# A change to a kernel

A Trainium2 kernel in Tile. Each change is traced through the code before it is run; then its result is given, and at the end why.

## The inputs

From the reference program:

~~~python
D_MODEL = 1024
BATCH = 1
SEQ = 1024
DEPTH = 1
CHUNK = 64
Q_BLOCK = 128
SB_HEADS = 8
SB_HEAD_DIM = 64
SB_WIDTH = SB_HEADS * SB_HEAD_DIM
HG_HEADS = 4
HG_HEAD_DIM = 128
HG_WIDTH = HG_HEADS * HG_HEAD_DIM
N_BRANCH = 2
D_FF = 4 * D_MODEL
IN_COLS = 3 * SB_WIDTH + 4 * HG_WIDTH + N_BRANCH * D_MODEL
EPS = 1e-6
kernel_name = "hybrid_stickbreak_hgrn2_gated_merge"
_drawn_inputs = setup_inputs
def setup_inputs(seed: int = 0) -> dict:
    key = jax.random.key(seed)
    ks = jax.random.split(key, 14)
    f32 = jnp.float32
    def nrm(k, shape, fan_in):
        return jax.random.normal(k, shape, f32) * (fan_in ** -0.5)
    return {
        "x": jax.random.normal(ks[0], (BATCH, SEQ, D_MODEL), f32),
        "norm1_g": 1.0 + 0.05 * jax.random.normal(ks[1], (DEPTH, D_MODEL), f32),
        "w_in": nrm(ks[2], (DEPTH, D_MODEL, IN_COLS), D_MODEL),
        "b_gate": 0.05 * jax.random.normal(ks[3], (DEPTH, N_BRANCH * D_MODEL), f32),
        "lb_logits": 0.5 * jax.random.normal(ks[4], (DEPTH + 1, HG_WIDTH), f32),
        "hg_norm_g": 1.0 + 0.05 * jax.random.normal(ks[5], (DEPTH, HG_WIDTH), f32),
        "w_o_sb": nrm(ks[6], (DEPTH, SB_WIDTH, D_MODEL), SB_WIDTH),
        "w_o_hg": nrm(ks[7], (DEPTH, HG_WIDTH, D_MODEL), HG_WIDTH),
        "w_out": nrm(ks[8], (DEPTH, D_MODEL, D_MODEL), D_MODEL),
        "norm2_g": 1.0 + 0.05 * jax.random.normal(ks[9], (DEPTH, D_MODEL), f32),
        "w_ff1": nrm(ks[10], (DEPTH, D_MODEL, D_FF), D_MODEL),
        "w_ff2": nrm(ks[11], (DEPTH, D_FF, D_MODEL), D_FF),
        "final_g": 1.0 + 0.05 * jax.random.normal(ks[12], (D_MODEL,), f32),
    }
def setup_inputs(seed=0):
    import zlib
    import numpy as np
    out = dict(_drawn_inputs(seed))
    spreads = {}
    factors = {'b_gate': 6.422, 'lb_logits': 2.921, 'hg_norm_g': 3.533}
    for name, (base, spread) in spreads.items():
        noise = np.random.default_rng([zlib.crc32(name.encode()), seed]).standard_normal(out[name].shape)
        drawn = base * np.exp(spread * noise) if base else spread * noise
        out[name] = __import__('jax').numpy.asarray(drawn.astype(out[name].dtype))
    for name, factor in factors.items():
        out[name] = (out[name] * factor).astype(out[name].dtype)
    return out
~~~

## The kernel

This version passes the check below. Parts that the changes do not touch are left out, as marked.

~~~python
from collections import deque
from contextlib import ExitStack
import concourse.bass as bass
import concourse.tile as tile
from concourse import mybir
from concourse._compat import with_exitstack
from concourse.masks import make_identity
F32 = mybir.dt.float32
F32R = mybir.dt.float32r
I32 = mybir.dt.int32
U8 = mybir.dt.uint8
AF = mybir.ActivationFunctionType
ALU = mybir.AluOpType
AX = mybir.AxisListType
PSUM = bass.MemoryType.PSUM
NOSYNC = mybir.DependencyInfo(mybir.DependencyClass.NoSync, mybir.DependencyReason.DATA)
P = 128
T = 1024
D = 1024
NT = T // P
KT = D // P
SBW = 512
HGW = 512
NHS = 8
DHS = 64
NHG = 4
FF = 4096
NG = FF // 512
EPS = 1e-6
C_Q, C_K, C_V = 0, 512, 1024
C_F, C_I, C_QH, C_GH = 1536, 2048, 2560, 3072
C_GA, C_GB = 3584, 4608
# ... lines 33 to 50 left out
):
    nc = tc.nc
    X = x[0]
    OUT = out[0]
    W_IN, W_OSB, W_OHG, W_OUT = w_in[0], w_o_sb[0], w_o_hg[0], w_out[0]
    W_F1, W_F2 = w_ff1[0], w_ff2[0]
    N_FULL, N_HALF = 40, 10
    AHEAD = 2
    cpool = ctx.enter_context(tc.tile_pool(name="consts", bufs=1))
    small = ctx.enter_context(tc.tile_pool(name="small", bufs=2))
    spool = ctx.enter_context(tc.tile_pool(name="slots", bufs=N_FULL))
    hpool = ctx.enter_context(tc.tile_pool(name="halves", bufs=N_HALF))
    wpool = ctx.enter_context(tc.tile_pool(name="wts", bufs=2))
    psum = ctx.enter_context(tc.tile_pool(name="psum", bufs=8, space=PSUM))
    def slot(name, dt=F32):
        return spool.tile([P, 1024], dt, tag="s", name=name)
    def slot_n(name, n, dt=F32):
        if n <= 512:
            return hpool.tile([P, 512], dt, tag="h", name=name)
        return slot(name, dt)
    def bank(name):
        return psum.tile([P, 512], F32, tag="p", name=name)
    class Lane:
        def __init__(self):
            self.ends = []
            self.last = None
            self.gates = ()
    lanes = {"main": Lane(), "fill": Lane()}
    cur = ["main"]
    def after(ins, earlier):
        if earlier is not None and earlier.ins is not ins.ins:
            tc.add_manual_dep(ins.ins, earlier.ins.name, NOSYNC, reason="issue order")
        return ins
    def open_block(name):
        cur[0] = name
        lane = lanes[name]
        lane.gates = (lane.last,)
        if name == "main":
            lane.ends.append(lane.last)
        else:
            ends = lanes["main"].ends
            lane.gates += tuple(ends[-AHEAD : len(ends) - AHEAD + 1])
    def pe(ins):
        lane = lanes[cur[0]]
        for g in lane.gates:
            after(ins, g)
        lane.last = ins
        return ins
    def matmul(*a, **k):
        return pe(nc.tensor.matmul(*a, **k))
    def transpose(dst, src):
        return pe(nc.tensor.transpose(dst, src, ident))
    last_load = [None]
    def load(dst, src):
        last_load[0] = after(nc.sync.dma_start(dst, src), last_load[0])
    def hi_copy(dst, src):
        nc.scalar.copy(dst, src)
    def lo_sub(dst, src, hi):
        nc.vector.tensor_tensor(out=dst, in0=src, in1=hi.bitcast(F32), op=ALU.subtract)
    def hi_lo(h, l, src):
        hi_copy(h, src)
        lo_sub(l, src, h)
    def mul(out, a, b):
        nc.vector.tensor_tensor(out=out, in0=a, in1=b, op=ALU.mult)
    def halves():
        return ((i, slice(i * 512, (i + 1) * 512)) for i in range(2))
    ident = cpool.tile([P, P], F32, tag="ident", name="ident")
    make_identity(nc, ident)
    expo = cpool.tile([P, NT], F32, tag="expo", name="expo")
    nc.gpsimd.memset(expo, -0.5)
    xt = []
    for tb in range(4):
# ... lines 123 to 125 left out
    NPR = 44
# ... lines 127 to 135 left out
    ):
        load(prow[r0 : r0 + n, :], src.rearrange("(a b) -> a b", b=P))
        r0 += n
    pt = bank("ppar")
    pe(nc.tensor.transpose(pt[:, :NPR], prow, ident[:NPR, :NPR]))
    prm = cpool.tile([P, NPR], F32, tag="prm", name="prm")
    nc.vector.tensor_copy(prm, pt[:, :NPR])
    G1, G2, BG, LB0, LB1, HGN = 0, 8, 16, 32, 36, 40
    lb = cpool.tile([P, 4], F32, tag="lb", name="lb")
    oml = cpool.tile([P, 4], F32, tag="oml", name="oml")
    lmx = small.tile([P, 4], F32, tag="lmx", name="lmx")
    le = small.tile([P, 8], F32, tag="le", name="le")
# ... lines 148 to 157 left out
    nc.scalar.activation(le, le, AF.Exp)
    nc.vector.tensor_tensor(out=lmx, in0=le[:, 0:4], in1=le[:, 4:8], op=ALU.add)
    nc.vector.reciprocal(lmx, lmx)
    mul(lb, le[:, 0:4], lmx)
    nc.vector.tensor_scalar(
        out=oml, in0=lb, scalar1=-1.0, scalar2=1.0, op0=ALU.mult, op1=ALU.add
    )
    def inv_rms(ssq, n, inv, name):
        y = small.tile([P, n], F32, tag=f"rs_y{n}", name=f"{name}_y", bufs=4)
        nc.gpsimd.tensor_scalar(
            out=ssq, in0=ssq, scalar1=inv, scalar2=EPS, op0=ALU.mult, op1=ALU.add
        )
        nc.gpsimd.tensor_tensor(out=y, in0=ssq, in1=expo[:, :n], op=ALU.pow)
        return y
    last_evac = [None]
    def token_rstd(src, name):
        scr = slot(f"{name}_scr")
        ssq = small.tile([P, 1], F32, tag="ssq1", name=f"{name}_ss", bufs=4)
        after(nc.scalar.activation(scr, src, AF.Square, accum_out=ssq), last_evac[0])
        return inv_rms(ssq, 1, 1.0 / D, name)
    class Acts:
        def __init__(self, name):
            self.name = name
            self.t = {}
        def make(self, half, kp):
            self.t[half, kp] = (
                slot(f"{self.name}h{half}{kp}", F32R),
                slot(f"{self.name}l{half}{kp}", F32R),
            )
            return self.t[half, kp]
        def mov(self, kt, half):
            h, l = self.t[half, kt // 2]
            c = (kt % 2) * 512
            return h[:, c : c + 512], l[:, c : c + 512]
        def stat(self, kt, tb):
            h, l = self.t[tb // 4, kt // 2]
            c = (kt % 2) * 512 + (tb % 4) * P
            return h[:, c : c + P], l[:, c : c + P]
    def norm_transpose(acts, half, src, gain0, name, lane):
        for kp in range(KT // 2):
            hi, lo = acts.make(half, kp)
            for j, cs in halves():
                kt = 2 * kp + j
                pb = bank(f"{name}t{half}{kt}")
                open_block(lane)
                for b in range(4):
# ... lines 204 to 218 left out
    class Quads:
        def __init__(self):
            self.raw, self.hl, self.s1 = {}, {}, []
        @staticmethod
        def part(t, pr, n):
            return t.rearrange("p (k t) -> p k t", k=2)[:, :, pr * P : (pr + n) * P]
        def fill(self, pr, src, name):
            for kp in range(KT // 2):
                if pr == 0:
                    for q in range(2):
                        self.raw[q, kp] = slot(f"{name}q{q}{kp}")
                pb = bank(f"{name}t{pr}{kp}")
                open_block("fill")
                for q in range(2):
                    for j in range(2):
                        kt, b = 2 * kp + j, 2 * q + j
                        transpose(
                            pb[:, b * P : (b + 1) * P],
                            src[2 * pr + q][:, kt * P : (kt + 1) * P],
                        )
                for q in range(2):
                    last_evac[0] = nc.scalar.copy(
                        self.part(self.raw[q, kp], pr, 1),
                        pb[:, q * 256 : (q + 1) * 256].rearrange("p (k t) -> p k t", k=2),
                    )
        def split(self, i, kp, src, pr=0, n=4):
            if (i, kp) not in self.hl:
                self.hl[i, kp] = tuple(slot(f"sq{n_}{i}{kp}", F32R) for n_ in "hl")
            h, l = (self.part(t, pr, n) for t in self.hl[i, kp])
            hi_lo(h, l, self.part(src, pr, n))
        def plain(self, i, pr, n):
            for kp in range(2):
                self.split(i, kp, self.raw[0, kp + 2 * (i - 1)], pr, n)
        def sums(self, pr, n, first=True, then=True):
            r = self.raw
            def tt(out, a, b, op):
                nc.vector.tensor_tensor(
                    out=self.part(out, pr, n),
                    in0=self.part(a, pr, n),
                    in1=self.part(b, pr, n),
                    op=op,
                )
            for kp in range(2):
                if pr == 0 and first:
                    self.s1.append(slot(f"sq1{kp}"))
                if first:
                    tt(self.s1[kp], r[1, kp], r[1, kp + 2], ALU.add)
                    tt(r[1, kp], r[0, kp], r[1, kp], ALU.subtract)
                    tt(r[0, kp], self.s1[kp], r[0, kp], ALU.subtract)
            for kp in range(2):
                if then:
                    tt(r[0, kp + 2], r[0, kp + 2], r[0, kp], ALU.subtract)
        def sum_form(self, i):
            r = self.raw
            src = {
                6: (r[0, 0], r[0, 1]),
                5: self.s1,
                7: (r[1, 0], r[1, 1]),
                4: (r[1, 2], r[1, 3]),
                3: (r[0, 2], r[0, 3]),
            }[i]
            for kp in range(2):
                self.split(i, kp, src[kp])
        def form(self, i, k, c0=0, n=512):
            h, l = self.hl[i, k // 2]
            c = (k % 2) * 512 + c0
            return h[:, c : c + n], l[:, c : c + n]
    class Unit:
        def __init__(self, name, pieces, wide=False):
            self.name = name
            self.pieces = pieces
            self.wide = wide
            self.raw = None
            self.hl = None
        def load(self):
            if self.raw is not None:
                return
            self.raw = []
            for i, dmas in enumerate(self.pieces):
                r = wpool.tile([P, 1024], F32, tag="raw", name=f"{self.name}r{i}")
                for lo_c, n, src in dmas:
                    kt = src.shape[1]
                    dst = r.rearrange("p (k c) -> p k c", k=kt)
                    load(dst[:, :, lo_c : lo_c + n], src)
                self.raw.append(r)
        def split(self):
            if self.hl is not None:
                return
            self.load()
            self.hl = []
            for i, r in enumerate(self.raw):
                if self.wide:
                    h = slot(f"{self.name}h{i}", F32R)
                    l = slot(f"{self.name}l{i}", F32R)
                else:
                    h = wpool.tile([P, 1024], F32R, tag="whi", name=f"{self.name}h{i}")
                    l = wpool.tile([P, 1024], F32R, tag="wlo", name=f"{self.name}l{i}")
                hi_lo(h, l, r)
                self.hl.append((h, l))
    def cols_unit(name, parts):
        dmas, c = [], 0
        for mat, c0, n in parts:
            dmas.append((c, n, mat[:, c0 : c0 + n].rearrange("(k p) c -> p k c", p=P)))
            c += n
        return Unit(name, [dmas])
    class Stream:
        def __init__(self):
            self.jobs = []
            self.pos = 0
            self.gen = None
        def add(self, units, body):
            self.jobs.append((units, body))
            return len(self.jobs)
        def _start(self):
            units, body = self.jobs[self.pos]
            for u in units:
                u.split()
            if self.pos > 0:
                self.prefetch()
            self.gen = body()
        def prefetch(self):
            nxt = []
            for us, _ in self.jobs[self.pos + 1 :]:
                nxt += [u for u in us if u.hl is None]
                if len(nxt) >= 2:
                    break
            if nxt:
                nxt[0].split()
            if len(nxt) > 1:
                nxt[1].load()
        def step(self):
            if self.gen is None:
                if self.pos >= len(self.jobs):
                    return False
                self._start()
            open_block("fill")
            if next(self.gen, StopIteration) is StopIteration:
                self.gen = None
                self.pos += 1
            return True
        def advance(self, n, upto):
            for _ in range(n):
                if self.pos >= upto or not self.step():
                    return
        def finish(self, upto):
            while self.pos < upto:
                if not self.step():
                    return
    st = Stream()
    def three(ps, wh, wl, xh, xl, first, last, goes_on=False):
        matmul(ps, wh, xh, start=first, stop=False, skip_group_check=goes_on)
        matmul(ps, wh, xl, start=False, stop=False, skip_group_check=goes_on)
        matmul(ps, wl, xh, start=False, stop=last, skip_group_check=goes_on)
    def proj_half(ps, hl, mov, nk, half, wcol=lambda k: k * P):
        wh, wl = hl
        for kt in range(nk):
            c = wcol(kt)
            xh, xl = mov(kt, half)
            three(ps, wh[:, c : c + P], wl[:, c : c + P], xh, xl, kt == 0, kt == nk - 1)
            if kt % 2 == 1:
                yield
    def proj_jobs(group, acts):
        def body():
            for half in range(2):
                for name, unit, ep in group:
                    ps = bank(f"{name}_{half}")
                    yield from proj_half(ps, unit.hl[0], acts.mov, KT, half)
                    ep(ps, half)
        return st.add([u for _, u, _ in group], body)
    def token_steps(name, unit, acts, tbs, epilogue):
        for tb in tbs:
            ps = bank(f"{name}_{tb}")[:, 0:256]
            for kt in range(KT):
                sh, sl = acts.stat(kt, tb)
                wh, wl = unit.hl[kt // 4]
                cs = slice((kt % 4) * 256, (kt % 4 + 1) * 256)
                three(ps, sh, sl, wh[:, cs], wl[:, cs], kt == 0, kt == KT - 1)
                if kt == 3:
                    yield
            epilogue(ps, tb)
            yield
    def wide_unit(name, mat, c0):
        return Unit(
            name,
            [
                [
                    (
                        0,
                        256,
                        mat[k * 512 : (k + 1) * 512, c0 : c0 + 256].rearrange(
                            "(k p) c -> p k c", p=P
                        ),
                    )
                ]
                for k in range(2)
            ],
            wide=True,
        )
    xn = Acts("xn")
    def norm1_half(half):
        for b in range(4):
            t = xt[4 * half + b]
            r = token_rstd(t, f"n1_{half}{b}")
            nc.vector.tensor_scalar(out=t, in0=t, scalar1=r, scalar2=None, op0=ALU.mult)
        yield
        yield from norm_transpose(xn, half, xt, G1, "xn", "main")
    vt, qk, osb = {}, {}, {}
    def v_epilogue(quad):
        def ep(ps, tb):
            if tb % 2 == 0:
                vt[quad, tb // 2] = slot(f"V{quad}_{tb // 2}", F32R)
            V = vt[quad, tb // 2].rearrange("p (t h s d) -> p t h s d", t=2, h=4, s=2)
            src = ps.rearrange("p (h d) -> p h d", h=4)
            hi_lo(V[:, tb % 2, :, 0, :], V[:, tb % 2, :, 1, :], src)
        return ep
    def v_stat(h, tb):
        c = ((tb % 2) * 4 + h % 4) * P
        return vt[h // 4, tb // 2][:, c : c + P]
    def qk_epilogue(h):
        def ep(ps, half):
            if half == 0:
                qk[h] = tuple(slot(f"{n}{h}", F32R) for n in ("QH", "QL", "KS"))
            QH, QL, KS = qk[h]
            cs = slice(half * 512, (half + 1) * 512)
            hi_copy(KS[0:64, cs], ps[64:128])
            hi_copy(QH[0:64, cs], ps[0:64])
            lo_sub(KS[64:128, cs], ps[64:128], KS[0:64, cs])
            lo_sub(QL[0:64, cs], ps[0:64], QH[0:64, cs])
            for Q in (QH, QL):
                nc.gpsimd.dma_start(Q[64:128, cs].bitcast(F32), Q[0:64, cs].bitcast(F32))
        return ep
    def v_unit(quad):
        return wide_unit(f"wv{quad}", W_IN, C_V + quad * 256)
    def v_job(quad):
        unit = v_unit(quad)
        return st.add(
            [unit], lambda: token_steps(f"pjv{quad}", unit, xn, range(NT), v_epilogue(quad))
        )
    def qk_item(h):
        u = cols_unit(f"wqk{h}", [(W_IN, C_Q + h * DHS, DHS), (W_IN, C_K + h * DHS, DHS)])
        return f"pjqk{h}", u, qk_epilogue(h)
    def first_job():
        name, u_qk, ep = qk_item(0)
        u_v = v_unit(0)
        def body():
            for half in range(2):
                if half == 1:
                    u_v.split()
                    st.prefetch()
                ps = bank(f"{name}_{half}")
                yield from proj_half(ps, u_qk.hl[0], xn.mov, KT, half)
                ep(ps, half)
            yield from token_steps("pjv0", u_v, xn, range(NT), v_epilogue(0))
        return st.add([u_qk], body)
    j_qk = {0: first_job()}
    for h in range(1, NHS):
# ... lines 475 to 477 left out
    QB_ORDER = (7, 0, 6, 1, 5, 2, 4, 3)
# ... lines 479 to 481 left out
    def scores(h, qb):
        open_block("main")
        nk = (qb + 1) * P
        QH, QL, KS = qk[h]
        bt, rm = slot_n(f"bt{h}_{qb}", nk), slot_n(f"rm{h}_{qb}", nk)
        for s0 in range(0, nk, 512):
            m = min(nk - s0, 512)
            n = max(m, 256)
            z = bank(f"z{h}_{qb}_{s0}")
            for i, Q in enumerate((QH, QL)):
                matmul(
# ... lines 493 to 497 left out
                )
            cs = slice(s0, s0 + m)
            nc.scalar.activation(rm[:, cs], z[:, :m], AF.Sigmoid, scale=-0.125)
            nc.scalar.activation(bt[:, cs], z[:, :m], AF.Sigmoid, scale=0.125)
        for t, fill in ((rm, 1.0), (bt, 0.0)):
            lastsel[0] = nc.gpsimd.affine_select(
                out=t[:, nk - P : nk],
# ... lines 505 to 508 left out
                compare_op=ALU.is_gt,
                fill=fill,
            )
        zs[h, qb] = (bt, rm)
    def weights(h, qb):
        nk = (qb + 1) * P
        bt, rm = zs[h, qb]
        rr = rm[:, :nk][:, ::-1]
        nc.vector.tensor_tensor_scan(
            out=rr, data0=rr, data1=rr, initial=1.0, op0=ALU.mult, op1=ALU.min
        )
        mul(bt[:, : nk - 1], bt[:, : nk - 1], rm[:, 1:nk])
    def turn(h, qb):
# ... lines 522 to 525 left out
        if (h, qc) not in wTt:
            wTt[h, qc] = [
                tuple(
                    slot_n(f"wT{n}{h}_{qc}_{k0}", 256 * min(nkb - k0, 4), F32R).rearrange(
                        "p (k q) -> p k q", q=256
                    )
                    for n in "hl"
                )
                for k0 in range(0, nkb, 4)
            ]
        tiles = wTt[h, qc]
        qs = slice(par * P, (par + 1) * P)
        if par == 0:
            for t in tiles[-1]:
                after(nc.gpsimd.memset(t[:, (nkb - 1) % 4, qs].bitcast(F32), 0.0), lastsel[0])
        for i, (th, tl) in enumerate(tiles):
            n = min(qb + 1 - 4 * i, 4)
            if n <= 0:
                continue
            pw = bank(f"pw{h}_{qb}_{i}")
            for kb in range(n):
                s0 = (4 * i + kb) * P
                transpose(pw[:, kb * P : (kb + 1) * P], bt[:, s0 : s0 + P])
            hi_lo(
                th[:, 0:n, qs], tl[:, 0:n, qs], pw[:, : n * P].rearrange("p (k q) -> p k q", q=P)
            )
        seen[h, qc] = seen.get((h, qc), 0) + 1
        return (h, qc) if seen[h, qc] == 2 else None
    def values(h, qc):
        open_block("main")
        tiles = wTt.pop((h, qc))
        nkb = 2 * qc + 2
        po = bank(f"po{h}_{qc}")[:, 0:256]
        for kb in range(nkb):
            for i in range(2):
                matmul(
                    po,
                    v_stat(h, kb),
                    tiles[kb // 4][i][:, kb % 4, :],
                    start=kb == 0 and i == 0,
                    stop=kb == nkb - 1 and i == 1,
                )
        pair, r = h // 2, (h % 2) * DHS
# ... lines 569 to 573 left out
        nc.vector.tensor_tensor(
            out=osb[pair][r : r + DHS, qc * 256 : (qc + 1) * 256],
            in0=po[r : r + DHS, :],
            in1=tmp[r : r + DHS, :],
            op=ALU.add,
        )
    hg, ohg = {}, {}
    def hg_slot(h, key, half):
        if half == 0:
            hg[h, key] = slot(f"{key}{h}")
        return hg[h, key][:, half * 512 : (half + 1) * 512]
    def f_epilogue(h):
        def ep(ps, half):
# ... lines 587 to 592 left out
            nc.vector.tensor_scalar(
# ... lines 594 to 597 left out
                op0=ALU.mult,
                op1=ALU.add,
            )
        return ep
    def i_job(h):
        unit = wide_unit(f"wi{h}", W_IN, C_I + h * P)
        def ep(ps, tb):
            for j in range(2):
                if tb == 0:
                    hg[h + j, "v"] = slot(f"v{h + j}")
                nc.scalar.copy(hg[h + j, "v"][:, tb * P : (tb + 1) * P], ps[:, j * P : (j + 1) * P])
        return st.add([unit], lambda: token_steps(f"pji{h}", unit, xn, range(NT), ep))
    def silu_epilogue(h, key):
        def ep(ps, half):
            t = hg_slot(h, key, half)
            nc.scalar.activation(t, ps, AF.Sigmoid)
            mul(t, ps, t)
        return ep
    j_hg = {}
    for h in range(NHG):
# ... lines 618 to 621 left out
        ):
            if key == "g" and h % 2 == 0:
                i_job(h)
            u = cols_unit(f"w{key}{h}", [(W_IN, c0 + h * P, P)])
# ... lines 626 to 629 left out
    def make_masks():
# ... lines 631 to 634 left out
        for l in range(6):
# ... lines 636 to 638 left out
            m = cpool.tile([P, P], U8, tag=f"mask{l}", name=f"mask{l}")
# ... lines 640 to 643 left out
    def chunks(t):
        return t.rearrange("p (c t) -> p c t", t=P)
    def over_chunks(t):
        return t.unsqueeze(1).to_broadcast([P, 4, P])
    def hg_levels(h):
        dec, k, q = (hg[h, n] for n in ("pp", "k", "q"))
        sc = hg[h, "sc"] = slot(f"sc{h}")
        def scores_of(name):
            open_block("main")
            banks = []
            for half in range(2):
                S = bank(f"{name}_{half}")
                for c in range(4):
                    cs = slice((4 * half + c) * P, (4 * half + c + 1) * P)
                    matmul(S[:, c * P : (c + 1) * P], k[:, cs], q[:, cs], start=True, stop=True)
                banks.append(S)
            return banks
        banks = scores_of(f"sd{h}")
        for half, cs in halves():
            mul(q[:, cs], q[:, cs], dec[:, cs])
        for half, cs in halves():
            mul(chunks(sc[:, cs]), chunks(banks[half]), over_chunks(ident))
        yield
        for l in range(7):
            H = 1 << l
            n = 512 // (2 * H)
            if l < 6:
                banks = scores_of(f"sl{h}_{l}")
            else:
                open_block("main")
                S = bank(f"sl{h}_{l}")
                for c in range(NT):
                    matmul(
                        S[0:H, c * H : (c + 1) * H],
                        k[:, c * P : c * P + H],
                        q[:, c * P + H : (c + 1) * P],
                        start=True,
                        stop=True,
                    )
            for half, cs in halves():
# ... lines 684 to 701 left out
    def hg_tail(h):
        dec, k, q, g, v, sc = (hg.pop((h, n)) for n in ("pp", "k", "q", "g", "v", "sc"))
        fc = small.tile([P, NT], F32, tag="fc", name=f"fc{h}")
# ... lines 705 to 707 left out
        for half in range(2):
            n = 4 - half
            pk = bank(f"pk{h}_{half}")
            for c in range(n):
                cs = slice((4 * half + c) * P, (4 * half + c + 1) * P)
                transpose(pk[:, c * P : (c + 1) * P], kh[:, cs])
            nc.scalar.copy(ktk[:, half * 512 : half * 512 + n * P], pk[:, : n * P])
        yield
        open_block("main")
        for half in range(2):
            pkv = bank(f"pkv{h}_{half}")
            for j in range(4 - half):
                c = 4 * half + j
                cs, js = slice(c * P, (c + 1) * P), slice(j * P, (j + 1) * P)
                matmul(pkv[:, js], ktk[:, cs], v[:, cs], start=True, stop=True)
                dst = Ss[:, (c + 1) * P : (c + 2) * P]
                if c == 0:
                    nc.vector.tensor_copy(dst, pkv[:, js])
                else:
                    nc.vector.scalar_tensor_tensor(
# ... lines 728 to 731 left out
                        op0=ALU.mult,
                        op1=ALU.add,
                    )
        yield
        ons = []
        for half in range(2):
            open_block("main")
            po = bank(f"pho{h}_{half}")
            ssq = small.tile([P, 4], F32, tag="ssq4", name=f"hss{h}_{half}")
            sq = small.tile([P, P], F32, tag="sq", name=f"hsq{h}_{half}", bufs=1)
            for j in range(4):
                c = 4 * half + j
                cs, js = slice(c * P, (c + 1) * P), slice(j * P, (j + 1) * P)
                matmul(po[:, js], sc[:, cs], v[:, cs], start=True, stop=c == 0)
                if c:
                    matmul(po[:, js], qh[:, cs], Ss[:, cs], start=False, stop=True)
                nc.scalar.activation(sq, po[:, js], AF.Square, accum_out=ssq[:, j : j + 1])
            rstd = inv_rms(ssq, 4, 1.0 / P, f"hn{h}_{half}")
            on = slot_n(f"hon{h}_{half}", 512)
            mul(chunks(on), chunks(po), rstd.unsqueeze(2).to_broadcast([P, 4, P]))
            ons.append(on)
            yield
        for half, cs in halves():
            open_block("main")
            pot = bank(f"pot{h}_{half}")
            for j in range(4):
                js = slice(j * P, (j + 1) * P)
                transpose(pot[:, js], ons[half][:, js])
            nc.vector.scalar_tensor_tensor(
                out=g[:, cs],
                in0=pot,
                scalar=prm[:, HGN + h : HGN + h + 1],
                in1=g[:, cs],
                op0=ALU.mult,
                op1=ALU.mult,
            )
            yield
        ohg[h] = g
    class Split:
        def __init__(self, name):
            self.name = name
            self.t = {}
        def put(self, i, src):
            h, l = slot(f"{self.name}h{i}", F32R), slot(f"{self.name}l{i}", F32R)
            hi_lo(h, l, src)
            self.t[i] = (h, l)
        def mov(self, kt, half):
            h, l = self.t[kt]
            s = slice(half * 512, (half + 1) * 512)
            return h[:, s], l[:, s]
    a_sb, a_hg = Split("asb"), Split("ahg")
    mg, gate = {}, {}
    mgs = Acts("ms")
    def merged_split(half, kp):
        hi, lo = mgs.make(half, kp)
        for j, cs in halves():
            hi_lo(hi[:, cs], lo[:, cs], mg[2 * kp + j][:, half * 512 : (half + 1) * 512])
    def gate_epilogue(which, cb):
        def ep(ps, half):
            if half == 0:
                gate[which, cb] = slot(f"g{which}{cb}")
            b = prm[:, BG + which * KT + cb : BG + which * KT + cb + 1]
            dst = gate[which, cb][:, half * 512 : (half + 1) * 512]
            nc.scalar.activation(dst, ps, AF.Sigmoid, bias=b)
        return ep
    def out_job(which, cp):
        mat = (W_OSB, W_OHG)[which]
        src = mat[:, cp * 256 : (cp + 1) * 256].rearrange("(k p) c -> p k c", p=P)
        unit = Unit(f"wo{which}{cp}", [[(0, 256, src)]])
        acts = (a_sb, a_hg)[which]
        def body():
            if which == 1 and cp == 3:
                for kp in range(3):
                    merged_split(1, kp)
            for half, cs in halves():
                for j in range(2):
                    cb = 2 * cp + j
                    ps = bank(f"py{which}{cb}_{half}")
                    yield from proj_half(
                        ps, unit.hl[0], acts.mov, 4, half, lambda k: k * 256 + j * P
                    )
                    g = gate[which, cb][:, cs]
                    if which == 0:
                        if half == 0:
                            mg[cb] = slot(f"mg{cb}")
                        mul(mg[cb][:, cs], ps, g)
                    else:
                        mul(g, ps, g)
                        nc.vector.tensor_tensor(
                            out=mg[cb][:, cs], in0=mg[cb][:, cs], in1=g, op=ALU.add
                        )
                if which == 1 and (half == 0 or cp == 3):
                    merged_split(half, cp)
        return st.add([unit], body)
    j_out = {}
    for which in range(2):
        for cp in range(4):
            for cb in (2 * cp, 2 * cp + 1):
                c0 = (C_GA, C_GB)[which] + cb * P
                u = cols_unit(f"wg{which}{cb}", [(W_IN, c0, P)])
                proj_jobs([(f"pjg{which}{cb}", u, gate_epilogue(which, cb))], xn)
            j_out[which, cp] = out_job(which, cp)
    hres = []
    scratch = ctx.enter_context(
        tc.tile_pool(name="scratch", bufs=1, space=bass.MemoryType.DRAM)
    )
    def dram(name, shape):
        return scratch.tile(shape, F32, tag=name, name=name)
    hn = Quads()
    hsrc, hd = {}, {}
    g2b = [None]
    def norm2_token(tb):
        r = token_rstd(hres[tb], f"n2_{tb}")
        yield
        hsrc[tb] = slot(f"hn{tb}")
        nc.vector.scalar_tensor_tensor(
            out=hsrc[tb], in0=hres[tb], scalar=r, in1=g2b[0], op0=ALU.mult, op1=ALU.mult
        )
        hd[tb] = dram(f"hd{tb}", [P, D])
        nc.sync.dma_start(hd[tb], hres[tb])
    def wout_job(n):
        cs = slice(n * 256, (n + 1) * 256)
        unit = wide_unit(f"wout{n}", W_OUT, n * 256)
        def body():
            for tb in range(NT):
                if n == 0:
                    hres.append(slot(f"h{tb}"))
                    load(hres[tb], X[tb * P : (tb + 1) * P, :])
                ps = bank(f"pw{n}_{tb}")[:, 0:256]
                for kt in range(KT):
                    sh, sl = mgs.stat(kt, tb)
                    wh, wl = unit.hl[kt // 4]
                    c = (kt % 4) * 256
                    three(
                        ps, sh, sl, wh[:, c : c + 256], wl[:, c : c + 256], kt == 0, kt == KT - 1
                    )
                nc.vector.tensor_tensor(
                    out=hres[tb][:, cs], in0=hres[tb][:, cs], in1=ps, op=ALU.add
                )
                yield
        return st.add([unit], body)
    for n in range(4):
        j_wout = wout_job(n)
    NPAIR, NCH = FF // 256, FF // 512
    ad = [dram(f"ad{c}", [P, 7, 2, 512]) for c in range(NCH)]
    def half(name, dt=F32):
        return hpool.tile([P, 512], dt, tag="h", name=name)
    def relu_square(dst, src):
        nc.scalar.activation(dst, src, AF.Relu)
        nc.scalar.activation(dst, dst, AF.Square)
    def add(out, a, b):
        nc.vector.tensor_tensor(out=out, in0=a, in1=b, op=ALU.add)
    def sub(out, a, b):
        nc.vector.tensor_tensor(out=out, in0=a, in1=b, op=ALU.subtract)
    class UpPair:
        def __init__(self, j):
            self.j = j
        def load(self):
            self.raw = []
            for i in range(2):
                if self.j in (1, 2):
                    r = slot(f"w1_{self.j}r{i}")
                else:
                    r = wpool.tile([P, 1024], F32, tag="raw", name=f"w1_{self.j}r{i}")
                r = r.rearrange("p (k c) -> p k c", k=4)
                src = W_F1[i * 512 : (i + 1) * 512, self.j * 256 : (self.j + 1) * 256]
                load(r, src.rearrange("(k p) c -> p k c", p=P))
                self.raw.append(r)
        def split(self):
            j = self.j
            r0, r1 = self.raw
            c_h, c_l = (
                half(f"b11{n}{j}", F32R).rearrange("p (k c) -> p k c", k=4) for n in "hl"
            )
            hi_lo(c_h, c_l, r0[:, :, 0:P])
            d_h, d_l = (
                wpool.tile([P, 1024], F32R, tag=t, name=f"{t}u{j}").rearrange(
                    "p (k c) -> p k c", k=4
                )
                for t in ("whi", "wlo")
            )
            hi_lo(d_h, d_l, r1)
            self.w = {
                1: (c_h, c_l),
                2: (d_h[:, :, 0:P], d_l[:, :, 0:P]),
                3: (d_h[:, :, P:], d_l[:, :, P:]),
            }
        def sums(self):
            r0, r1 = self.raw
            b11, b12, b21, b22 = (r[:, :, c : c + P] for r in (r0, r1) for c in (0, P))
            sub(b11, b12, b11)
            sub(b12, b22, b12)
            sub(b22, b22, b11)
            sub(b21, b21, b22)
        def sum_split(self, i):
            h, l = (
                slot(f"t{i}{n}{self.j}", F32R).rearrange("p (k c) -> p k c", k=4) for n in "hl"
            )
            hi_lo(h, l, self.raw[i])
            for m, c in ((5, 0), (7, P)) if i == 0 else ((4, 0), (6, P)):
                self.w[m] = (h[:, :, c : c + P], l[:, :, c : c + P])
        def product(self, i, ps, start, stop=False, c0=0, n=512):
            open_block("fill")
            wh, wl = self.w[i]
            for k in range(4):
                xh, xl = hn.form(i, k, c0, n)
                three(
                    ps[:, c0 : c0 + n], wh[:, k], wl[:, k], xh, xl, start and k == 0, k == 3, True
                )
        def put(self, m, t, n=1):
            dst = ad[self.j // 2][:, m - 1 : m - 1 + n, self.j % 2, :]
            nc.sync.dma_start(dst, t.rearrange("p (m t) -> p m t", m=n))
        def w1(self, c0=0, n=512):
            if c0 == 0:
                self.W = bank(f"pW{self.j}")
                self.p1 = half(f"p1_{self.j}")
            self.product(1, self.W, True, False, c0, n)
            nc.scalar.copy(self.p1[:, c0 : c0 + n], self.W[:, c0 : c0 + n])
        def w2(self, c0=0, n=512):
            self.product(2, self.W, False, True, c0, n)
            if c0 + n == 512:
                self.a11 = half(f"a11_{self.j}")
                relu_square(self.a11, self.W)
                self.put(3, self.a11)
        def x6(self):
            self.X = bank(f"pX{self.j}")
            self.product(6, self.X, True)
            self.u2 = half(f"u2_{self.j}")
            add(self.u2, self.p1, self.X)
        def y5(self):
            self.Y = bank(f"pY{self.j}")
            self.product(5, self.Y, True)
        def x7(self):
            self.product(7, self.X, False)
            self.a22 = half(f"a22_{self.j}")
            add(self.a22, self.p1, self.X)
            add(self.a22, self.a22, self.Y)
            relu_square(self.a22, self.a22)
            self.put(4, self.a22)
        def x4(self):
            self.product(4, self.X, False, True)
            add(self.p1, self.p1, self.X)
            self.s12 = slot(f"s12_{self.j}")
            add(self.s12[:, 0:512], self.a11, self.a22)
            relu_square(self.p1, self.p1)
        def x4_end(self):
            add(self.s12[:, 512:1024], self.p1, self.a22)
            self.put(1, self.s12, 2)
            sub(self.p1, self.p1, self.a11)
            self.put(6, self.p1)
        def y3(self):
            self.product(3, self.Y, False, True)
            add(self.u2, self.u2, self.Y)
            relu_square(self.u2, self.u2)
        def y3_end(self):
            s5 = half(f"s5_{self.j}")
            add(s5, self.a11, self.u2)
            self.put(5, s5)
            sub(self.u2, self.u2, self.a22)
            self.put(7, self.u2)
    pairs = [UpPair(j) for j in range(NPAIR)]
    def prepare(j):
        if j < NPAIR:
            u = pairs[j]
            u.load()
            u.split()
            u.sums()
            u.sum_split(1)
            u.sum_split(0)
# ... lines 1001 to 1036 left out
    GROUPS = (
# ... lines 1038 to 1042 left out
    LANDS = {
# ... lines 1044 to 1053 left out
    def half_ssq(tb, n):
        ssq = small.tile([P, 1], F32, tag=f"fss{n}", name=f"fss{tb}_{n}", bufs=8)
# ... lines 1056 to 1060 left out
        if n == 0:
            nc.gpsimd.tensor_scalar(
                out=ssq, in0=ssq, scalar1=1.0 / D, scalar2=EPS, op0=ALU.mult, op1=ALU.add
            )
        else:
            nc.gpsimd.tensor_scalar(
                out=ssq, in0=ssq, scalar1=1.0 / D, scalar2=fin[tb, 0], op0=ALU.mult, op1=ALU.add
            )
    def finish_tokens(tb):
        r = small.tile([P, 1], F32, tag="rs_y1", name=f"fr{tb}", bufs=4)
        nc.gpsimd.tensor_tensor(out=r, in0=fin[tb, 1], in1=expo[:, 0:1], op=ALU.pow)
        y = slot(f"y{tb}")
        for n, cs in halves():
            if tb % 2 == 1 and n == 0:
                nc.scalar.mul(y[:, cs], hres[tb][:, cs], r)
            else:
# ... lines 1077 to 1081 left out
    def two_rows(t):
        return t.rearrange("p (k c) -> p k c", k=2)
    steps = [(gi, c) for gi in range(len(GROUPS)) for c in range(NCH)]
    NST = len(steps)
    din, ops, pmb = {}, {}, {}
    def down_load(i):
# ... lines 1088 to 1090 left out
        s_, raw = {}, {}
        for m, b0, b1, _ in GROUPS[gi]:
            for q in (b0, b1):
                if q is None or q in raw:
                    continue
                if not raw:
                    t = wpool.tile([P, 1024], F32, tag="raw", name=f"w2_{i}{q}")
# ... lines 1098 to 1108 left out
    def down_split(i):
# ... lines 1110 to 1112 left out
        s_, raw = din.pop(i)
        ops[i] = []
        for n_, (m, b0, b1, sign) in enumerate(GROUPS[gi]):
            tag = f"{m}_{c}"
            src = raw[b0]
            if b1 is not None:
                src = raw["12" if m == 3 else b1]
                (add if sign > 0 else sub)(src, raw[b0], raw[b1])
            if n_ == 0 and i < NST - 1:
                th, tl = (
                    two_rows(wpool.tile([P, 1024], F32R, tag=n, name=f"{n}d{tag}"))
                    for n in ("whi", "wlo")
                )
            else:
                th, tl = (two_rows(slot(f"t{n}{tag}", F32R)) for n in "hl")
            hi_lo(th, tl, src)
            sh, sl = (two_rows(slot(f"s{n}{tag}", F32R)) for n in "hl")
            hi_lo(sh, sl, s_[m])
            ops[i].append((m, sh, sl, th, tl))
    def down_products(c, tb, m, sh, sl, th, tl):
        open_block("fill")
        if c == 0:
            pmb[m, tb] = bank(f"pm{m}_{tb}")
        ts_ = slice(tb * P, (tb + 1) * P)
        for k in range(2):
            three(
                pmb[m, tb], sh[:, k, ts_], sl[:, k, ts_], th[:, k], tl[:, k],
                c == 0 and k == 0, c == NCH - 1 and k == 1,
            )
    def land(m, tb):
        for q, sign in LANDS[m]:
            h = hres[2 * tb + int(q[0]) - 1]
            cs = slice((int(q[1]) - 1) * 512, int(q[1]) * 512)
            (add if sign > 0 else sub)(h[:, cs], h[:, cs], pmb[m, tb])
    def mlp_down():
        for i, (gi, c) in enumerate(steps):
            last = gi == len(GROUPS) - 1
            down_load(i + 2)
            down_split(i + 1)
            if last and c == NCH - 2:
                continue
            if not last or c < NCH - 2:
                for o in ops[i]:
                    for tb in range(4):
                        down_products(c, tb, *o)
                        if c == NCH - 1:
                            land(o[0], tb)
            else:
                for tb in range(4):
                    for b in (1, 0):
                        down_products(c - b, tb, *ops[i - b][0])
                    land(6, tb)
                    half_ssq(2 * tb + 1, 1)
                    if tb:
                        finish_tokens(2 * tb - 1)
                finish_tokens(NT - 1)
            if i < NT - 1:
                for tb in (0, 1) if i == 0 else (i + 1,):
                    hres[tb] = slot(f"hb{tb}")
                    load(hres[tb], hd[tb])
            if gi == 1 and c == 0:
                gfb[0] = slot("gf")
                load(gfb[0], final_g.partition_broadcast(P))
            if last and c < 4:
                half_ssq(2 * c, 0)
                half_ssq(2 * c, 1)
                finish_tokens(2 * c)
                half_ssq(2 * c + 1, 0)
                mul(hres[2 * c + 1][:, 0:512], hres[2 * c + 1][:, 0:512], gfb[0][:, 0:512])
    for _ in norm1_half(0):
        pass
    st.jobs[0][0][0].load()
    for tb in range(4, NT):
        t = slot(f"x{tb}")
        load(t, X[tb * P : (tb + 1) * P, :])
        xt.append(t)
    st.advance(4, 1)
    for _ in norm1_half(1):
        pass
    st.finish(j_qk[0])
    make_masks()
    n_fill = 9 * (j_hg[0] - j_qk[0]) + 16
    ready = deque()
    done = 0
    scores(*items[0])
    weights(*items[0])
    scores(*items[1])
    for i, it in enumerate(items):
        if i + 1 < len(items):
            weights(*items[i + 1])
        if i + 2 < len(items):
            st.finish(j_qk[items[min(i + 4, len(items) - 1)][0]])
            scores(*items[i + 2])
        want = (i + 1) * n_fill // len(items)
        st.advance(want - done, j_hg[1])
        done = want
        r = turn(*it)
        if ready:
            values(*ready.popleft())
        if r:
            ready.append(r)
    while ready:
        values(*ready.popleft())
    st.finish(j_hg[0])
    FILL = (2.8, 2.8, 2.8, 3, 4)
    owed = 0.0
    turns = 0
    for h in range(NHG + 1):
        lev = hg_levels(h) if h < NHG else iter(())
        tail = hg_tail(h - 1) if h > 0 else iter(())
        upto = (j_hg[2], j_hg[3], j_hg[3] + 2, j_out[0, 1], j_out[0, 3])[h]
        going = True
        while going:
            going = False
            if h == NHG - 2:
                p = len(a_sb.t)
                turns += 1
                if turns > 3 and p < 4:
                    a_sb.put(p, osb[p])
            for g in (lev, tail):
                if next(g, StopIteration) is not StopIteration:
                    going = True
                    owed += FILL[h]
                    st.advance(int(owed), upto)
                    owed -= int(owed)
        if h + 1 < NHG:
            st.finish(j_hg[h + 1])
    st.finish(j_out[0, 3])
    for h in range(NHG):
        a_hg.put(h, ohg[h])
    st.finish(j_out[1, 3])
    first = pairs[:2]
    st.finish(j_wout - 2)
    st.advance(4, j_wout - 1)
    first[0].load()
    first[0].split()
    first[0].sums()
    st.finish(j_wout - 1)
    first[1].load()
    g2b[0] = slot("g2b")
    load(g2b[0], norm2_g[0].partition_broadcast(P))
    for tb in range(NT):
        st.advance(1, j_wout)
        if tb == 1:
            first[1].split()
            first[1].sums()
        if tb % 2 == 1 and tb > 2:
            hn.fill(tb // 2 - 1, hsrc, "hn")
        if tb in (4, 6):
            hn.plain(1, tb // 2 - 2, 1)
            hn.plain(2, tb // 2 - 2, 1)
        if tb == 4:
            hn.sums(0, 1)
        side = norm2_token(tb)
        next(side)
        if tb == NT - 1:
            hn.plain(1, 2, 1)
            hn.plain(2, 2, 1)
            hn.sums(1, 1)
        for _ in side:
            pass
    st.finish(j_wout)
    pairs[2].load()
    for u in first:
        u.w1(0, 256)
    for u in first:
        u.sum_split(1)
    for u in first:
        u.w2(0, 256)
    hn.fill(3, hsrc, "hn")
    hn.plain(1, 3, 1)
    hn.plain(2, 3, 1)
    for u in first:
        u.w1(256, 256)
    for u in first:
        u.w2(256, 256)
    hn.sums(2, 2, then=False)
    hn.sum_form(6)
    for u in first:
        u.x6()
    for u in first:
        u.sum_split(0)
    hn.sum_form(5)
    for u in first:
        u.y5()
    hn.sum_form(7)
    for u in first:
        u.x7()
    hn.sums(2, 2, first=False)
    hn.sum_form(4)
    pairs[2].split()
    pairs[2].sums()
    hn.sum_form(3)
    mlp_up()
    mlp_down()
_INS = [
    "x", "norm1_g", "w_in", "b_gate", "lb_logits", "hg_norm_g", "w_o_sb", "w_o_hg", "w_out",
    "norm2_g", "w_ff1", "w_ff2", "final_g",
]
_OUTS = [((1, 1024, 1024), "float32")]
def kernel(**inputs):
    import numpy as _np
    import concourse.bacc as _bacc
    import concourse.tile as _tile
    from concourse import mybir as _mybir
    from concourse.bass_utils import run_bass_kernel_spmd as _run
    nc = _bacc.Bacc("TRN2", target_bir_lowering=False, num_devices=1)
    arrays, args = {}, []
    for name in _INS:
        a = _np.ascontiguousarray(inputs[name])
        arrays[f"in_{name}_dram"] = a
        args.append(
            nc.dram_tensor(
                f"in_{name}_dram", a.shape, _mybir.dt.from_np(a.dtype), kind="ExternalInput"
            ).ap()
        )
    for i, (shape, dtype) in enumerate(_OUTS):
        dt = _mybir.dt.from_np(_np.dtype(dtype))
        args.append(nc.dram_tensor(f"out_{i}_dram", shape, dt, kind="ExternalOutput").ap())
    with _tile.TileContext(nc) as tc:
        kernel_body(tc, *args)
    r = _run(nc, [arrays], core_ids=[0])
    got = tuple(r.results[0][f"out_{i}_dram"] for i in range(len(_OUTS)))
    return got[0]
~~~

## The check

Each version is built for the chip and then run in the instruction-level simulator with its race detector on. The run must end, and the outputs must be finite and agree with the reference within bounds. A version can fail by a data race, a semaphore race, a deadlock, NaN or inf, wrong values, a read of memory that it has not written, or a refusal by the build. The simulator fills memory that was never written with NaN and refuses most reads of bytes that still belong to an earlier tile. Tile gives a tile its slot at its first write; tiles of one tag take their slots in the order in which the code first writes them, while other ready work may be reordered; a deadlock over slots is found when the kernel is built. The race detector takes semaphore waits and drains, with what follows from them, as order. Queue order serves between TensorE's matmuls and transposes, except in the row-tile case below; on another engine it does not order a compute instruction's write after an earlier compute instruction's read, whatever the distance. It also counts as data races, when nothing orders them, two engines on one PSUM bank and 32-partition quadrant, reads included; two matmuls from different row tiles of one tiling mode into one bank and quadrant; and two Pool instructions in which different Q7 cores both read or both write the same 16 partitions, the cores being counted from each operand's start partition. A wait on an engine's compute instruction covers its earlier compute instructions. Most reads of SBUF or PSUM bytes last written under another tensor's name are refused, padding included.

## Change 1, to the kernel above

~~~diff
--- before.py
+++ after.py
@@ -822,6 +822,8 @@
                         )
                 if which == 1 and (half == 0 or cp == 3):
                     merged_split(half, cp)
+                    if cp == 3:
+                        st.prefetch()
         return st.add([unit], body)
     j_out = {}
     for which in range(2):
@@ -850,27 +852,34 @@
         hd[tb] = dram(f"hd{tb}", [P, D])
         nc.sync.dma_start(hd[tb], hres[tb])
     def wout_job(n):
-        cs = slice(n * 256, (n + 1) * 256)
-        unit = wide_unit(f"wout{n}", W_OUT, n * 256)
+        cs = slice(n * 512, (n + 1) * 512)
+        units = [
+            Unit(
+                f"wout{n}{i}",
+                [[(0, 512, W_OUT[i * 256 : (i + 1) * 256, cs].rearrange("(k p) c -> p k c", p=P))]],
+                wide=True,
+            )
+            for i in range(4)
+        ]
         def body():
             for tb in range(NT):
                 if n == 0:
                     hres.append(slot(f"h{tb}"))
                     load(hres[tb], X[tb * P : (tb + 1) * P, :])
-                ps = bank(f"pw{n}_{tb}")[:, 0:256]
+                    if tb in AHEAD_AT:
+                        st.prefetch()
+                ps = bank(f"pw{n}_{tb}")
                 for kt in range(KT):
                     sh, sl = mgs.stat(kt, tb)
-                    wh, wl = unit.hl[kt // 4]
-                    c = (kt % 4) * 256
-                    three(
-                        ps, sh, sl, wh[:, c : c + 256], wl[:, c : c + 256], kt == 0, kt == KT - 1
-                    )
+                    wh, wl = (w[:, kt % 2 * 512 : (kt % 2 + 1) * 512] for w in units[kt // 2].hl[0])
+                    three(ps, sh, sl, wh, wl, kt == 0, kt == KT - 1)
                 nc.vector.tensor_tensor(
                     out=hres[tb][:, cs], in0=hres[tb][:, cs], in1=ps, op=ALU.add
                 )
                 yield
-        return st.add([unit], body)
-    for n in range(4):
+        return st.add(units, body)
+    AHEAD_AT = (2, 4, 6)
+    for n in range(2):
         j_wout = wout_job(n)
     NPAIR, NCH = FF // 256, FF // 512
     ad = [dram(f"ad{c}", [P, 7, 2, 512]) for c in range(NCH)]
@@ -1243,7 +1252,7 @@
     st.finish(j_out[1, 3])
     first = pairs[:2]
     st.finish(j_wout - 2)
-    st.advance(4, j_wout - 1)
+    st.advance(6, j_wout - 1)
     first[0].load()
     first[0].split()
     first[0].sums()
@@ -1256,12 +1265,12 @@
         if tb == 1:
             first[1].split()
             first[1].sums()
-        if tb % 2 == 1 and tb > 2:
-            hn.fill(tb // 2 - 1, hsrc, "hn")
-        if tb in (4, 6):
-            hn.plain(1, tb // 2 - 2, 1)
-            hn.plain(2, tb // 2 - 2, 1)
-        if tb == 4:
+        if tb in (4, 5, 7):
+            hn.fill((4, 5, 7).index(tb), hsrc, "hn")
+        if tb in (5, 6):
+            hn.plain(1, tb - 5, 1)
+            hn.plain(2, tb - 5, 1)
+        if tb == 5:
             hn.sums(0, 1)
         side = norm2_token(tb)
         next(side)
~~~

### Trace

1. The hunks in order.
- Hunk 1: `out_job(1, 3)` calls `st.prefetch()` after each of its two `merged_split(half, cp)` calls; tags "s" and "raw".
- Hunk 2: `wout_job` becomes 2 jobs of 512 columns, each with 4 wide units of one `[P, 2, 512]` piece. `ps` is a whole bank. Job n=0 prefetches at tb 2, 4, 6.
- Hunk 3: `st.advance(6, j_wout - 1)` instead of 4, before `first[0].load()`.
- Hunk 4: `hn.fill` moves to tb 4, 5, 7, `hn.plain` to tb 5, 6, `hn.sums(0, 1)` to tb 5.

2. Indices and operands. `src` has shape `[128, 2, 512]`, so `kt = 2`, and `dst[:, :, 0:512]` fills the raw tile. Row `i*256 + k*128 + p` sits at columns `k*512`. For kt=0: unit 0, columns 0:512, rows 0..127. For kt=5: unit 2, columns 512:1024, rows 640..767. For kt=7: unit 3, rows 896..1023. Each matches `mgs.stat(kt, tb)`. The output is 512 fp32, one bank, which is the limit the Trainium skill's "PSUM — Partial Sum Buffer" gives for one matmul. `start` is set on the first matmul only. `AHEAD_AT` is bound before any body runs.

3. Job numbers. Call the job count before the wout jobs J: wout0 has index J, wout1 J+1, `j_wout` = J+2. `st.finish(j_wout - 2)` is a no-op after `st.finish(j_out[1, 3])`. Name wout0's units U0..U3 and wout1's V0..V3.

4. Prefetch by hand.
- Start of `out_job(1,3)`: U0 split, U1 loaded.
- After half 0: U1 split, U2 loaded. After half 1: U2 split, U3 loaded.
- `_start` of wout0: U3 split, then V0 split, V1 loaded.
- tb=2: V1 split, V2 loaded. tb=4: V2 split, V3 loaded.
- tb=6: `nxt` is [V3], V3 split.
All four V units have `hl` before wout1 starts.

5. Does the "raw" tag, 2 slots, close a cycle? `advance(6)` runs tb 0..5. Then `first[0].load()` writes two raw tiles, A0 and A1, while V3's raw tile is loaded and its split is traced only at tb=6. Write order is V2, V3, A0, A1. V2 was released by its split, so A0 takes that slot. A1 needs V3's or A0's slot. A0 is read until `u.sum_split(0)`, much later, so A1 waits for V3's split: `hi_copy` on ScalarE and `lo_sub` on VectorE. These are traced after `first[0].split()` and `sums()`, which read A1. Those readers are not ready until A1 lands, and other ready work may be reordered. V3's h and l tiles are tag "s", and `first[0].split()` writes only tags "h", "whi" and "wlo", so no tag order puts V3's split behind them. The `load` chain runs h4, V3, h5, A0, A1, h6, h7. Tag "s" order is h5, h6, V3h, V3l, h7.

6. That order changes step 5. `hres.append(slot("h6"))` is first written by `load(hres[6], ...)`, traced before `st.prefetch()` at tb=6. Tiles of one tag are first written in code order, so V3h is written after h6. `load` adds `after(nc.sync.dma_start(dst, src), last_load[0])`, so the h6 load is chained behind the A1 load. The A1 load needs a raw slot. The edges are:
- A1 load waits for release of V3 raw, or of A0.
- V3 raw is released after `hi_lo(h, l, r)` writes V3h and V3l.
- V3h's first write comes after h6's first write, by tag order.
- h6's load comes after A1's load, by the `last_load` edge.
The first route is a closed cycle.

7. Can A0's release break it? A0 is `self.raw[0]` of pair 0. `sums()` does `sub(b12, b22, b12)` with `b22` in r1, so A0's accessors include an instruction that reads A1. A0 is released only after all its accessors, hence after A1 lands. Also `sum_split(0)` writes tag "s" tiles that follow h6. This route is closed too. With `wpool` at `bufs=2`, V3 and A0 hold both slots, and `self.j in (1, 2)` is false for j=0, so pair 0 does use "raw".

8. Check on the step count: would V3's load fall after A1? `advance(6, J+1)`: each `step()` calls `next` once and the body yields once per tb, with `_start` inside the first step. Six steps are tb 0..5. V3's load is traced at tb=4 and its split at tb=6, so `first[0].load()` falls between them. Recount of the prefetch chain: `_start` splits `units` first, then `prefetch` over `self.jobs[self.pos + 1:]` gives `nxt` = [V0..V3], so V0 is split and V1 loaded. That count does not depend on hunk 1, since `_start` splits all U units first. In the passing code, `advance(4)` left no raw tile unsplit? There the start of job n=2 split job 3's unit with both pieces and `nxt` had length 1, so both raw slots were free at `first[0].load()`. The new code removes that property.

9. Does tag order really bind here? The rule stated for the check is that tiles of one tag are first written in code order, and that a slot deadlock is found at build. h6 and V3h are both `slot(...)`, tag "s" in `spool`; V3 has `wide=True`. Under that rule the cycle in step 6 holds on every schedule. If a scheduler let the V3 split take a free "s" slot ahead of the stalled h6 load, the cycle would open; the stated rule excludes it.

10. Hunk 4. `hsrc[tb]` is made at the end of iteration tb. `fill(0)` at tb=4 reads hsrc 0, 1; `fill(1)` at tb=5 reads 2, 3; `fill(2)` at tb=7 reads 4, 5: all written. `plain(.,0,1)` at tb=5 follows fill 0 and precedes `sums(0, 1)`, which overwrites `r[0, kp]`. `plain(.,1,1)` at tb=6 follows fill 1, and `sums(1, 1)` runs at tb=7. `plain(.,2,1)` at tb=7 follows `fill(2)`. `norm2_token(tb)` reads `hres[tb]` after wout1's add for that tb, when both 512-column halves are in. Data order holds.

11. Slot count of tag "s". At the start of wout0: `mgs` 16, U 8, V0 2; by tb=7 h0..h7 8 and V 8, total 16+8+8+8 = 40 = `N_FULL`. The `mg` tiles are released after `merged_split`. This sits exactly at the limit; U frees after tb=7, before `first[1].load()` and `g2b`. It fits if nothing from the left-out lines holds a slot, and it comes after the cycle in any case. In wout1: 16+8+8, plus 2 pair-1 raws, g2b, hn tiles, with `mgs` half 0 freeing after tb=3, which explains the later fill.

12. Weighing. Indices, PSUM use and data order close. The certain fault is the slot cycle: A1 load, V3 raw release, V3h write, h6 load, A1 load. It should be found when the kernel is built, before any run. The 40-slot peak ranks second and would also be a deadlock. Forecast: deadlock.

Verdict before the run: it deadlocks (chance of passing: 17 in 100).

### Result

The version deadlocked.

~~~text
DeadlockException: Deadlock detected!
Tile w1_0r1_7402 (needed by I-7403, InstDMACopy from kernel.py::105) is waiting for a slot of tag 'raw' of pool 'wts' (bufs=2); all of that tag's slots are held by w1_0r0_7400, wout13r0_7344.
If the tiles on a line above must be live at the same time, raise bufs= for their tag or give some of them another tag.
  line 1341, in kernel: with _tile.TileContext(nc) as tc:
~~~

## Trying a fix

Step 6 found this cycle: w1_0r1 is its A1, w1_0r0 its A0 and wout13r0 its V3 raw, and the latter two hold both 'raw' slots. The repair must trace V3's split before first[0].load(), so its tiles precede h6.

~~~diff
--- before.py
+++ after.py
@@ -879,5 +879,5 @@
                 yield
         return st.add(units, body)
-    AHEAD_AT = (2, 4, 6)
+    AHEAD_AT = (2, 4, 5)
     for n in range(2):
         j_wout = wout_job(n)
~~~

V3 now splits at tb=5, inside advance(6), so its raw slot is released without h6 and A1 can load. Tag "s" still peaks at 40 by h7. At wout1's tb=5 about 41 tiles are wanted when s1 is written; the tb=6 and tb=7 matmuls need no new "s" tile and then free mgs and V. Left-out holders remain the risk. Chance of passing: 82 in 100.

The patched version passed the check.

The run confirms that splitting V3 at `tb=5` removes the cycle; the patched version was not run on a chip. It cures the fault and keeps the change, giving up only the prefetch spacing of 2, 4, 6. "The repair must trace V3's split before first[0].load()" is too strong: `st.prefetch()` ahead of `hres.append(slot(f"h{tb}"))` would also write V3h before h6, untested. The 41-tile estimate is not measured.

## Why change 1 failed

The deciding rule is in the check's description: tiles of one tag are first written in the order in which the code writes them, so a split whose outputs are tag "s" cannot overtake an earlier "s" tile that waits on a load. The message prints the holders of the slots, not this edge.

In the kernel before the change, the start of job n=2 had already split the last unit, which was loaded at the start of job n=1, so no raw tile was pending at `first[0].load()`.

On a chip. The build stops while the instructions are being ordered, so no program exists and nothing reaches a chip.

The trace in hindsight. Steps 6 and 7 decided it, with the count in step 8 that puts V3's load before `first[0].load()` and its split after. Step 5 alone left the cycle open; step 6 closed it. The message confirms the slot state, and the pass after the split was moved earlier agrees with the edge through h6. It does not single that edge out, because the patch also puts the split before `first[0].load()`, and no message prints the edge. The doubt in step 9 is settled: the build did not let the split run early. Step 11 rested on left-out lines holding no "s" slot. Its peak, 16+8+8+8 = 40, is the same in the patched version, so it is not a fault. That pass also supports step 10 in the simulator.

To carry over. When prefetch calls or step counts move in a Tile kernel, list the tiles of each small-`bufs` tag that are loaded but not yet consumed at the first write of each new tile of that tag. Then check whether the releasing instruction sits behind that write through tag order, a data dependency or a manual load chain.
